# A change to a kernel

A Trainium2 kernel in raw Bass. Each change is traced through the code before it is run; then its result is given, and at the end why.

## The inputs

From the reference program:

~~~python
D_MODEL = 1024
BATCH = 1
SEQ = 256
DEPTH = 2
CHUNK = 64
Q_BLOCK = 128
N_A_LAYERS = DEPTH // 2
N_B_LAYERS = DEPTH - N_A_LAYERS
RWKV_HEAD = 64
RWKV_HEADS = D_MODEL // RWKV_HEAD
DECAY_LORA = 64
ICLR_LORA = 64
GATE_LORA = 160
LNX_EPS = 64e-5
MLA_HEADS = 16
QK_NOPE = 64
QK_ROPE = 32
V_HEAD = 64
Q_LORA = 384
KV_LORA = 256
ROPE_THETA = 10000.0
NEG_INF = -1e30
D_FF = 2816
CONV_W = 3
NORM_EPS = 1e-6
ROPE_THETA_2 = 500000.0
ROPE_FRACTION = 4
N_MIXERS = 2
DIFF_HEAD_DIM = 64
DIFF_HEADS = D_MODEL // (2 * DIFF_HEAD_DIM)
DIFF_V_DIM = 2 * DIFF_HEAD_DIM
DSA_HEAD_DIM = 64
DSA_HEADS = D_MODEL // DSA_HEAD_DIM
DSA_Q_RANK = D_MODEL // 4
IDX_HEADS = 8
IDX_DIM = 64
TOPK_MAX = 256
D_FF_2 = 4 * D_MODEL
N_DIFF_LAYERS = (DEPTH + 1) // 2
N_DSA_LAYERS = DEPTH // 2
_drawn_inputs = setup_inputs
def setup_inputs(seed=0):
    out = dict(first_inputs(seed))
    for name, value in second_inputs(seed + 1).items():
        if name != "x":
            out[name + "_2"] = value
    return out
def setup_inputs(seed=0):
    import zlib
    import numpy as np
    out = dict(_drawn_inputs(seed))
    spreads = {}
    factors = {'ffn_conv_b': 4.873,
     'a_w1': 6.473,
     'a_w2': 6.807,
     'norm_mix_2': 4.338,
     'norm_mlp_2': 3.507,
     'diff_q_norm_2': 8.0,
     'diff_k_norm_2': 8.0,
     'diff_lam_q1_2': 4.913,
     'diff_lam_k1_2': 8.0,
     'diff_subln_2': 5.899,
     'dsa_cq_norm_2': 7.153,
     'dsa_q_norm_2': 8.0,
     'dsa_k_norm_2': 8.0}
    for name, (base, spread) in spreads.items():
        noise = np.random.default_rng([zlib.crc32(name.encode()), seed]).standard_normal(out[name].shape)
        drawn = base * np.exp(spread * noise) if base else spread * noise
        out[name] = __import__('jax').numpy.asarray(drawn.astype(out[name].dtype))
    for name, factor in factors.items():
        out[name] = (out[name] * factor).astype(out[name].dtype)
    return out
~~~

## The kernel

This version passes the check below. Parts that the changes do not touch are left out, as marked.

~~~python
from contextlib import ExitStack
import math
import numpy as np
import concourse.bass as bass
from concourse import mybir
F32 = mybir.dt.float32
F32R = mybir.dt.float32r
I32 = mybir.dt.int32
ALU = mybir.AluOpType
ACT = mybir.ActivationFunctionType
AX_X = mybir.AxisListType.X
P = 128
T = 256
NT = T // P
D = 1024
KT = D // P
# ... lines 17 to 43 left out
ROWS = [("g0_res", D), ("g0_fres", D), ("g1_res", D), ("g1_fres", D), ("lnx_w", D), ("lnx_b", D),
# ... lines 45 to 58 left out
def program(nc, d, out_d):
    COL, NCOL = offsets(COLS)
    ROW, NROW = offsets(ROWS)
    CON, NCON = offsets(CONSTS)
    ctx = ExitStack()
    with ctx:
        place = {}
        free = [nc.sbuf_base + -nc.sbuf_base % 32]
        def sb(name, shape, dt=F32):
# ... lines 68 to 72 left out
        def sem(name):
            return ctx.enter_context(nc.semaphore(name))
        ps = ctx.enter_context(nc.psum_tensor("ps", [P, 8, 512], F32))
# ... lines 76 to 80 left out
        hT = sb("hT", [P, KT, T])
        xn = sb("xn", [P, NT, D])
        cols = sb("cols", [P, NCOL])
        rows = sb("rows", [P, NROW])
# ... lines 85 to 88 left out
        st = sb("st", [P, 256])
        gt = sb("gt", [P, 4 * 64])
        hs = sb("hs", [P, 16])
# ... lines 92 to 111 left out
        ident = cst("ident")
# ... lines 113 to 141 left out
        al_rdy = sem("al_rdy")
# ... lines 143 to 151 left out
        rms_rdy = sem("rms_rdy")
        xn_rdy = sem("xn_rdy")
        tp_rdy = sem("tp_rdy")
        hv_rdy = sem("hv_rdy")
        ha_rdy = sem("ha_rdy")
# ... lines 157 to 161 left out
        x_done = sem("x_done")
        f1_rdy = sem("f1_rdy")
# ... lines 164 to 167 left out
        gate_rdy = sem("gate_rdy")
# ... lines 169 to 183 left out
               "mm", "cpv", "cpa",
               "mean", "cen", "sqr", "rstd", "yn",
               "g", "gx", "cv", "bv"]}
# ... lines 187 to 192 stand in the diff
        hd_rdy = sem("hd_rdy")
        pre = {n: sem("at_" + n) for n in
               ["tsm", "src",
# ... lines 196 to 201 left out
                "o", "ov",
# ... lines 203 to 273 left out
        def tbank(name, i):
            if name == "n0":
                return i
# ... lines 277 to 283 stand in the diff
            ["lnxc0", "lnxc1", "lnxc2", "lnxc3", "ckv", "cq", "dq", "dk", "scq", "kidx", "sq", "sk"])}
        MG = {MI["ffn0"]: 0, MI["ffn1"]: 1}
        NI = {n: i for i, n in enumerate(["n0", "nf0", "n1", "nf1", "n2", "nm0", "n3", "nm1"])}
        def x_at(mi, t, half=1):
            return 4 * mi + 2 * t + half + 1
        INST = ["ffn0", "ffn1", "mlp0", "mlp1"]
# ... lines 290 to 321 left out
        S0 = {w: 2 * SPLIT[a_at[w]] for w in INST}
# ... lines 323 to 354 left out
        diag = dl[:, 0:T].rearrange("p (t n) -> p t n", t=NT)
# ... lines 356 to 413 left out
        def head_rows(i):
            return slice(CH * i, CH * i + CH)
# ... lines 416 to 421 stand in the diff
        c = Carve()
        m_q = c(3072).rearrange("p (t h n) -> p t h n", t=2, h=H)
# ... lines 424 to 546 left out
        def _(sp):
# ... lines 548 to 561 left out
            def ffn_loads(w, gate_up):
                n = INST.index(w)
                a0, g0 = a_at[w], G0[w]
# ... lines 565 to 641 left out
            sp.wait_ge(tp_rdy, 4 * (TI["o0"] + 1))
# ... lines 643 to 647 left out
            sp.wait_ge(m_rdy, 2 * (MI["ffn0"] + 1))
# ... lines 649 to 661 left out
            for t, half, o0, o1 in ((0, 1, 0, D), (1, 0, 0, 512), (1, 1, 512, D)):
                sp.wait_ge(x_done, x_at(7, t, half))
                sp.dma_start(od[:, t, o0:o1], x[:, t, o0:o1]).then_inc(out_done, 16)
            sp.wait_ge(out_done, 48)
        @block.tensor
        def _(pe):
# ... lines 668 to 670 left out
            def turn_heads(name, half):
                if name == "o2":
                    pe.wait_ge(xn_rdy, 2 * XN[name] + half + 1)
                else:
                    pe.wait_ge(pre["ov"], {"o1": 8, "o3": 32}[name] + 8 * half)
                if half == 0:
                    pe.wait_ge(pre["s"], {"o1": 16, "o2": 32, "o3": 48}[name])
                for t in range(NT):
                    for k in range(4 * half, 4 * half + 4):
# ... lines 680 to 682 left out
                        if t == 1 and k % 2:
                            last.then_inc(tp_rdy, 1)
            def turn16(name):
                for t in range(NT):
                    if name in XN:
                        pe.wait_ge(xn_rdy, 2 * XN[name] + t + 1)
                    for k in range(KT):
                        o = (k % 2) * T + t * P
                        dst = ps[:, tbank(name, k // 2), o:o + P]
                        if name in LATE:
                            if k == 0:
                                pe.wait_ge(x_done, x_at(NI[name] - 1, t, 1 - t))
# ... lines 695 to 700 stand in the diff
                            if t == 0 and k == KT - 1:
                                if name != "n0":
                                    keep(1, 0)
                        else:
                            last = nc.tensor.transpose(dst, xn[:, t, k * P:(k + 1) * P], ident)
                        if t == 1 and k % 2:
                            last.then_inc(tp_rdy, 1)
            def turn_tokens():
                rdy = 2 * XN["o0"]
                for c in range(NCK):
# ... lines 711 to 713 left out
                    for p in range(KT):
# ... lines 715 to 720 left out
                        if c == NCK - 1 and p % 2:
                            last.then_inc(tp_rdy, 1)
# ... lines 723 to 725 left out
            def keep(n, b):
                for _ in range(n):
                    mm(ps[:, b, 0:T], ident, con[:, 0:T], start=True, stop=True)
            def wait_hT(name):
                pe.wait_ge(hv_rdy, 4 * (TI[name] + 1))
                pe.wait_ge(ha_rdy, 4 * (TI[name] + 1))
# ... lines 732 to 749 left out
            def split_slot(a, banks, name=None, done=None, between=None, inside=None,
                           second_heads=None):
                n = A[a][0][2]
                for half in range(2):
                    ks = range(4 * half, 4 * half + 4)
                    pe.wait_ge(ah_rdy, 2 * SPLIT[a] + half + 1)
                    def product(t, left, right, start=False, stop=False, ready=None, ks=ks):
                        for k in ks:
                            if ready is not None and name and t == 0 and k % 2 == 0:
                                pe.wait_ge(ready, 4 * TI[name] + k // 2 + 1)
# ... lines 760 to 763 left out
                    if done is m_rdy and half == 1:
                        pe.wait_ge(al_rdy, 2 * SPLIT[a] + half + 1)
# ... lines 766 to 770 left out
                    if name and half == 0:
# ... lines 772 to 774 left out
                        pe.wait_ge(al_rdy, 2 * SPLIT[a] + 1)
# ... lines 776 to 783 left out
                    else:
# ... lines 785 to 790 left out
                        pe.wait_ge(al_rdy, 2 * SPLIT[a] + half + 1)
# ... lines 792 to 799 left out
            def out_proj(n):
                a = a_at["wo%d" % n]
                mi = MI["o%d" % n]
                if mi:
                    pe.wait_ge(x_done, x_at(mi - 1, 1))
                if n:
                    pe.wait_ge(pre["ov"], (None, 15, 23, 39)[n])
# ... lines 807 to 810 left out
                split_slot(a, banks, name, job_rdy, between, inside)
            def ffn(w, nf):
                n = INST.index(w)
# ... lines 814 to 823 stand in the diff
                                   hTh[:, k, :], start=(part is Ah and k == 0), stop=False)
                    for k in range(KT):
                        if k % 2 == 0:
                            pe.wait_ge(hv_rdy, 4 * TI[n_in] + k // 2 + 1)
                        for j in range(2):
# ... lines 829 to 834 stand in the diff
                    for j in range(2):
                        o = ps[:, 4 + 2 * half + j, :]
                        if j == 0:
                            pe.wait_ge(ah_rdy, ch * 2 + (S0[w] + half + 1))
# ... lines 839 to 846 left out
                        if j == 0:
                            pe.wait_ge(al_rdy, ch * 2 + (S0[w] + half + 1))
# ... lines 849 to 851 left out
                        if single and j == 0 and nf == 1:
                            last.then_inc(gate_rdy, 1)
                    last.then_inc(f1_rdy, 1)
                def second_pair(ch):
# ... lines 856 to 863 left out
                    pe.wait_ge(bl_rdy, ch * 2 + (2 * g0 + 1))
                    pe.wait_ge(h_rdy, ch * 2 + (2 * g0 + 1))
# ... lines 866 to 870 left out
                    pe.wait_ge(bl_rdy, ch * 2 + (2 * g0 + 2))
                    pe.wait_ge(h_rdy, ch * 2 + (2 * g0 + 2))
# ... lines 873 to 878 left out
                def second(ch, half, first_one=False, last_one=False):
                    pe.wait_ge(bl_rdy, ch * 2 + (2 * g0 + half + 1))
                    pe.wait_ge(h_rdy, ch * 2 + (2 * g0 + half + 1))
                    if first_one and MI[w]:
                        pe.wait_ge(x_done, x_at(MI[w] - 1, 1))
# ... lines 884 to 1126 left out
            for u, name in ORDER:
# ... lines 1128 to 1221 left out
                elif (u, name) == (7, "h2"):
                    gates_narrow((0, 1))
            need(6, "Y")
            gates_wide((2, 3))
            gates_narrow((2, 3))
# ... lines 1227 to 1233 stand in the diff
                pe.wait_ge(pre["tsm"], n)
                for k in range(kts):
                    for t in range(NT):
                        o = (k % 2) * T + t * P
                        last = nc.tensor.transpose(ps[:, b0 + k // 2, o:o + P],
                                                   src[:, t, k * P:(k + 1) * P], ident)
                last.then_inc(dn["turn"], 1)
            def down(i, b0, w, hi, lo, hi_rdy, lo_rdy):
                n0 = 0 if i == 0 else 4 * TI["n1"]
# ... lines 1243 to 1262 left out
            def up(j0, w, cols_, hi, lo, wh, wl, n):
# ... lines 1264 to 1295 left out
            def attend(layer, qt, kt, v, dv, softs, values=None, behind_first=None,
# ... lines 1297 to 1323 left out
                def out(h):
                    pe.wait_ge(pre["pte"], h0 + h + 1)
                    if h0 + h >= 2:
                        pe.wait_ge(pre["ov"], h0 + h - 1 + (diff and h in (1, 2)))
# ... lines 1328 to 1387 left out
            pe.wait_ge(job_out, J["qt1"][0] + 4)
            attend(0, lambda u: m_QT[0:QD, u, :], lambda u: m_KT[0:QD, u, :],
# ... lines 1390 to 1396 stand in the diff
            turn16("n2")
            def last_job(b):
                return max(j for j in range(J["din2"][0] + 2) if bank(j) == b)
            def turn_pairs(j, banks):
                for i, b in enumerate(banks):
                    for k in (2 * i, 2 * i + 1):
                        for t in range(NT):
                            o = (k % 2) * T + t * P
                            last = nc.tensor.transpose(ps[:, b, o:o + P],
                                                       d_p[:, j, t, k * P:(k + 1) * P], ident)
# ... lines 1407 to 1421 left out
            def values(part):
# ... lines 1423 to 1428 left out
                else:
                    pe.wait_ge(al_rdy, n + 1)
# ... lines 1431 to 1444 left out
            pe.wait_ge(al_rdy, n + 1)
# ... lines 1446 to 1522 left out
        def _(act):
            chain = [0]
            A_ = nc.scalar.activation
            def link(ins):
                chain[0] += 1
                ins.then_inc(act_c, 1)
                act.wait_ge(act_c, chain[0])
            eps = con[:, CON["eps"][0]:CON["eps"][0] + 1]
# ... lines 1531 to 1542 left out
            def norm(name):
                n = NI[name]
                for t in range(NT):
                    if n:
                        act.wait_ge(x_done, x_at(n - 1, t))
                    else:
                        act.wait_ge(x_in, 16 * (t + 1))
                    link(A_(xn[:, t, :], x[:, t, :], ACT.Square, accum_out=st[:, t:t + 1]))
                    A_(st[:, 2 + t:3 + t], st[:, t:t + 1], ACT.Sqrt, bias=eps, scale=1.0 / D
                       ).then_inc(rms_rdy, 1)
            def late_norm(name):
                for t in range(NT):
                    act.wait_ge(x_done, x_at(NI[name] - 1, t))
                    ins = A_(xn[:, t, :] if LATE[name] else junk, x[:, t, :], ACT.Square,
                             accum_out=st[:, t:t + 1])
                    if LATE[name] == 0:
                        ins.then_inc(rms_rdy, 1)
                        act.wait_ge(rms_rdy, 2 * NI[name] + t + 1)
                if LATE[name]:
                    link(ins)
                    A_(st[:, 2:4], st[:, 0:2], ACT.Sqrt, bias=eps, scale=1.0 / D).then_inc(rms_rdy, 2)
            def scaled(dst, p, t):
                return A_(dst, p, ACT.Copy, scale=st[:, 4 + t:5 + t])
            def turned(name, gain, gain2=None):
                n = TI[name]
                for k in range(4, 8):
                    act.wait_ge(tp_rdy, 4 * n + k // 2 + 1)
# ... lines 1570 to 1572 left out
                    if gain:
                        A_(hT[:, k, :], src, ACT.Copy, scale=col(gain, k)).then_inc(ha_rdy, 1)
                    else:
                        nc.scalar.copy(hT[:, k, :], src).then_inc(ha_rdy, 1)
            def head_root(name, i):
                root(name, st[:, 192 + 32 * i:224 + 32 * i], st[:, 128 + 32 * i:160 + 32 * i], HD, eps)
            def square(dst, src, at, ready=None):
                ins = A_(dst, src, ACT.Square, accum_out=hs[:, at:at + 1])
                if ready is None:
                    link(ins)
                else:
                    ins.then_inc(sq_rdy, 1)
                    act.wait_ge(sq_rdy, ready)
            def part_mean(dst, at):
                link(A_(hs[:, dst:dst + 1], hs[:, at:at + 1], ACT.Identity, bias=eps, scale=1.0 / D))
            def whole_root(dst, at, part):
                return A_(st[:, dst:dst + 1], hs[:, at:at + 1], ACT.Sqrt, bias=hs[:, part:part + 1],
                          scale=1.0 / D)
            def res_late_root(mi):
                for t, first, out in ((0, 1, 4), (1, 3, 0)):
                    act.wait_ge(m_rdy, 2 * mi + t + 1)
                    square(ps[:, out, :], ps[:, first, :], 4 * t, ready=2 * mi + t + 1)
                    part_mean(4 * t + 1, 4 * t)
                    act.wait_ge(wm_rdy, 2 * mi + t + 1)
                    square(ps[:, first - 1, :], ps[:, first - 1, :], 4 * t + 2)
                    whole_root(10 + t, 4 * t + 2, 4 * t + 1).then_inc(msd_rdy, 1)
            def first_halves(mi):
                for t in range(NT):
                    act.wait_ge(wm_rdy, 2 * mi + t + 1)
                    square(ps[:, 2 * t, :], ps[:, 2 * t, :], 4 * t)
                    part_mean(4 * t + 1, 4 * t)
            def res_norm(mi):
                def own(t):
# ... lines 1606 to 1625 stand in the diff
                    last = f(ps[:, bank(j) if b is None else b, :])
                last.then_inc(job_out, 1)
            def turned_split(name, gain=None, pairs_=range(4)):
                n = TI[name]
                for b in pairs_:
                    act.wait_ge(tp_rdy, 4 * n + b + 1)
                    if gain is None:
                        last = nc.scalar.copy(hTh[:, 2 * b:2 * b + 2, :].rearrange("p k t -> p (k t)"),
                                              ps[:, tbank(name, b), :])
                    for k in (2 * b, 2 * b + 1) if gain else ():
# ... lines 1636 to 1647 left out
            def round_a(w, ch, par, half):
                a0, g0 = a_at[w], G0[w]
                ap = (a0 + par) % 2
                act.wait_ge(a_loaded[ap], ch * 16 + (32 * ((a0 + par) // 2 + 1) - 16 * par))
                if not isinstance(ch, int) or ch >= 1:
                    act.wait_ge(f1_rdy, ch * 2 + (2 * g0 + half - 1))
                nc.scalar.copy(a_split(w, Ah, half), a_half(w, ap, half)).then_inc(ah_rdy, 1)
            def round_b(w, ch, par, half):
                g0 = G0[w]
                bp, n = (g0 + par) % 2, b_len(w)
                act.wait_ge(b_loaded[bp], ch * 16 + (32 * ((g0 + par) // 2 + 1) - 16 * par))
# ... lines 1659 to 1662 left out
            def ffn_start(w, half):
                act.wait_ge(*a_free[S0[w] + half - 2])
                round_a(w, 0, 0, half)
            def ffn(w, gelu, then=None, norm_name=None):
                g0 = G0[w]
                if gelu:
                    round_b(w, 0, 0, 0)
                def step(ch, par):
                    last = isinstance(ch, int) and ch == NCH[w] - 1
                    for half in range(2):
# ... lines 1673 to 1677 left out
                        if not gelu or not (start or end):
                            act.wait_ge(f1_rdy, n)
# ... lines 1680 to 1698 left out
                    if then == "sin" and isinstance(ch, int) and ch == NCH[w] - 2:
                        act.wait_ge(uq_in, 16)
                        for k in range(2):
                            nc.scalar.copy(s_uqh[:, k, :], s_uq[:, k, :]).then_inc(uq["hi"], 1)
# ... lines 1703 to 1760 left out
            for s in range(4):
                act.wait_ge(wk["az"], s + 1)
                for q in range(2):
                    last = A_(fm(aT)[:, 2 * s + q, :], ps[:, s, q * T:(q + 1) * T], ACT.Sigmoid,
                              bias=col("a0", 2 * s + q))
# ... lines 1766 to 1806 left out
            A_(eN, Lc, ACT.Exp, scale=-1.0).then_inc(wk["exp"], 1)
# ... lines 1808 to 1812 left out
            nc.scalar.copy(vxh[:, :, :], fm(MIXES[5][1])).then_inc(vp["xh"], 1)
# ... lines 1814 to 1823 left out
            nc.scalar.copy(bsum, ps[:, bank(J["bonus"][0]), 0:CH]).then_inc(wk["bsc"], 1)
# ... lines 1825 to 1835 left out
            for m in range(2):
                act.wait_ge(wk["bt"], m + 1)
                nc.scalar.copy(btk_at(m, 2), ps[:, 2 + m, :]).then_inc(wk["btc"], 1)
# ... lines 1839 to 1843 left out
            for u, name in ORDER:
# ... lines 1845 to 1851 left out
                nc.scalar.copy(dst, ps[:, lane_bank(u, name), 0:256]).then_inc(wk["cpa"], 1)
# ... lines 1853 to 1863 left out
            turned_split("o0")
# ... lines 1865 to 1867 left out
                round_slot(a_at["wo0"] + 1, half)
            first_halves(0)
# ... lines 1870 to 1876 stand in the diff
                act.wait_ge(rdy, n)
                nc.scalar.copy(MW[i][0], MW[i][1]).then_inc(dn["hi"], 1)
            act.wait_ge(f1_rdy, 2 * (G0["ffn0"] + NCH["ffn0"]))
            round_m(0, a_loaded[a_kvd], 32 * (a_at["kvd"] // 2 + 1))
            res_late_root(1)
            def head_roots(half):
                o = slice(4 * half, 4 * half + 4)
                by_tile = lambda c: st[:, c:c + 16].rearrange("p (t h) -> p t h", t=NT)[:, :, o]
                A_(by_tile(40), by_tile(24), ACT.Sqrt, bias=eps, scale=0.5 / HD
                   ).then_inc(pre["osd"], 1)
            def attend(layer, softs):
# ... lines 1888 to 1895 left out
                def squares(h):
                    act.wait_ge(pre["ov"], h0 + h + 1)
# ... lines 1898 to 1902 left out
                for u in range(16):
# ... lines 1904 to 1909 left out
                    A_(pr[:, i, 0:P], s_[:, (u0 + u) % 3, 0:P], ACT.Exp, bias=nm[:, 0:1],
                       scale=-1.0, accum_out=sm[:, 0:1])
                    A_(pr[:, i, P:384], s_[:, (u0 + u) % 3, P:384], ACT.Exp, bias=nm[:, 1:2],
                       scale=-1.0, accum_out=sm[:, 1:2]).then_inc(pre["e"], 1)
# ... lines 1914 to 1931 left out
            for b in range(4):
                act.wait_ge(tp_rdy, 4 * TI["n1"] + b + 1)
# ... lines 1934 to 1944 left out
            act.wait_ge(rs_rdy, LATE["n1"])
# ... lines 1946 to 1951 left out
            def latent(n, b0, dst, gain, kts):
                act.wait_ge(dn["turn"], n)
                for k in range(kts):
                    last = A_(dst[:, k, :], ps[:, b0 + k // 2, (k % 2) * T:(k % 2) * T + T], ACT.Copy,
                              scale=col(gain, k))
# ... lines 1957 to 1988 left out
            for s in range(8, 12):
                act.wait_ge(dn["kt"], s + 1)
                h = 2 * s - 8
                nc.scalar.copy(m_QT[0:QD, h:h + 2, :].rearrange("p h t -> p (h t)"),
                               ps[0:QD, turn_at(s), :]).then_inc(dn["qto"], 1)
            attend(0, m_soft)
            turned_split("o1")
            prime(ACT.Sqrt)
            for half in range(2):
                round_slot(a_at["wo1"] + 1, half)
            first_halves(2)
# ... lines 2000 to 2006 stand in the diff
            turned_split("n2", "n0_mix")
            round_slot(a_at["din"], 1)
            late_norm("n2")
            act.wait_ge(rs_rdy, LATE["n2"])
# ... lines 2011 to 2052 left out
            act.wait_ge(rs_rdy, LATE["n3"])
# ... lines 2054 to 2064 left out
            aside(1, 3, *[lambda p, k=k: A_(s_cqTh[:, k, :], p[:, k * T:(k + 1) * T], ACT.Copy,
                                            scale=col("cq_n", k)) for k in range(2)])
# ... lines 2067 to 2110 left out
        def _(pool):
            chain = [0]
            G = nc.gpsimd
            def link(ins):
                chain[0] += 1
                ins.then_inc(pool_c, 1)
                pool.wait_ge(pool_c, chain[0])
# ... lines 2118 to 2130 left out
            def empty_halves(qz, n):
                link(G.memset(pairs(qz)[64:128, :, 0, :], 0.0))
                G.memset(pairs(qz)[0:64, :, 1, :], 0.0).then_inc(qz_rdy, 1)
                pool.wait_ge(qz_rdy, n)
            def rest_slot(a, half):
                n = 2 * SPLIT[a] + half
                pool.wait_ge(al_rdy, n)
                pool.wait_ge(ah_rdy, n + 1)
                G.tensor_tensor(k_half(Al[:, half, :], a, 0), k_half(ringA[:, a % 2, :], a, half),
                                k_half(Ah[:, half, :], a, 0).bitcast(F32), ALU.subtract
                                ).then_inc(al_rdy, 1)
# ... lines 2142 to 2165 left out
            def group_norm(c):
# ... lines 2167 to 2169 left out
                G.tensor_tensor(groups(y), groups(y), bc(g, 2, 64), ALU.subtract).then_inc(wk["cen"], 1)
# ... lines 2171 to 2173 left out
                link(G.tensor_tensor(y, y, row("lnx_w")[:, 0:512], ALU.mult))
                G.tensor_tensor(y, y, chunk(vtok, c), ALU.add).then_inc(wk["yn"], 1)
# ... lines 2176 to 2194 left out
            pool.wait_ge(job_rdy, J["v2"][0] + 2)
            with_bonus(3, bv3).then_inc(wk["bv"], 1)
            for c in (1, 2):
# ... lines 2198 to 2203 stand in the diff
            pool.wait_ge(dn["hi"], 1)
# ... lines 2205 to 2210 stand in the diff
            pool.wait_ge(a_loaded[a_at["wo2"] % 2], 32 * (a_at["wo2"] // 2 + 1))
            pool.wait_ge(*a_free[2 * SPLIT[a_at["wo2"]] - 2])
            hi, wide = Ah[:, 0, :], k_half(ringA[:, a_at["wo2"] % 2, :], a_at["wo2"], 0)
            for o in range(0, 2048, 512):
                last = G.tensor_copy(hi[:, o:o + 512], wide[:, o:o + 512])
            last.then_inc(ah_rdy, 1)
            pool.wait_ge(al_rdy, 2 * SPLIT[a_at["wo2"]])
            pool.wait_ge(ah_rdy, 2 * SPLIT[a_at["wo2"]] + 1)
            for o in range(0, 2048, 256):
                last = G.tensor_tensor(Al[:, 0, o:o + 256], wide[:, o:o + 256],
                                       hi[:, o:o + 256].bitcast(F32), ALU.subtract)
            last.then_inc(al_rdy, 1)
            pool.wait_ge(x_done, x_at(MI["mlp0"], 1))
# ... lines 2224 to 2232 left out
        def _(dve):
            chain = [0]
            V = nc.vector
            def link(ins):
                chain[0] += 1
                ins.then_inc(dve_c, 1)
                dve.wait_ge(dve_c, chain[0])
            def late_scale(name):
                dve.wait_ge(rms_rdy, 2 * NI[name] + 2)
                if LATE[name]:
                    V.reciprocal(st[:, 4:6], st[:, 2:4]).then_inc(rs_rdy, 1)
# ... lines 2244 to 2246 left out
            def norm(name, tiles=range(NT)):
                for t in () if name in LATE else tiles:
                    dve.wait_ge(rms_rdy, 2 * NI[name] + t + 1)
                    link(V.reciprocal(st[:, 4 + t:5 + t], st[:, 2 + t:3 + t]))
                    V.tensor_scalar(diag[:, t, :], ident, st[:, 4 + t:5 + t], None, ALU.mult
                                    ).then_inc(xn_rdy, 1)
            def turned(name, gain, gain2=None):
                n = TI[name]
                for k in range(4):
                    dve.wait_ge(tp_rdy, 4 * n + k // 2 + 1)
# ... lines 2257 to 2266 left out
            def rest_part(w, part):
                o = slice(4 * part, 4 * part + 4)
                dve.wait_ge(ah_rdy, S0[w] + 1)
                return V.tensor_tensor(a_split(w, Al, 0)[:, o], a_half(w, a_at[w] % 2, 0)[:, o],
                                       a_split(w, Ah, 0)[:, o].bitcast(F32), ALU.subtract)
            def first_halves(mi):
                dve.wait_ge(rows_in, 16)
                dve.wait_ge(*a_free[2 * SPLIT[a_at["wo%d" % (mi // 2)]] + 1])
                for t in range(NT):
# ... lines 2276 to 2282 stand in the diff
                def root(t):
                    dve.wait_ge(msd_rdy, 2 * mi + t + 1)
                    link(V.reciprocal(st[:, 12 + t:13 + t], st[:, 10 + t:11 + t]))
# ... lines 2286 to 2291 stand in the diff
                summed(0, lo)
                summed(0, hi)
                dve.wait_ge(sq_rdy, 2 * mi + 2)
# ... lines 2295 to 2306 stand in the diff
                    return V.tensor_tensor(xn[:, t, o], mview(t)[:, o], row(gain)[:, o], ALU.mult)
                def root(t):
                    dve.wait_ge(msd_rdy, 2 * mi + t + 1)
                    link(V.reciprocal(st[:, 12 + t:13 + t], st[:, 10 + t:11 + t]))
                def summed(t, o):
                    V.scalar_tensor_tensor(x[:, t, o], xn[:, t, o], st[:, 12 + t:13 + t], x[:, t, o],
                                           ALU.mult, ALU.add).then_inc(x_done, 1)
                dve.wait_ge(rows_in, 16)
                dve.wait_ge(m_rdy, 2 * mi + 1)
                weighted(0, lo).then_inc(wm_rdy, 1)
                dve.wait_ge(sq_rdy, 2 * mi + 1)
                weighted(0, hi)
                dve.wait_ge(half_rdy, mi // 2 + 1)
# ... lines 2320 to 2322 left out
                dve.wait_ge(sq_rdy, 2 * mi + 2)
# ... lines 2324 to 2328 left out
                dve.wait_ge(x_done, x_at(mi, 1))
            def res_plain(mi, name=None):
                if name:
                    late_scale(name)
                for t in range(NT):
                    if t == 0 or not name:
                        dve.wait_ge(m_rdy, 2 * mi + t + 1)
                    for o0, o1 in ((0, D),) if t == 0 else ((0, 512), (512, D)):
                        if t and name:
                            if o0:
                                dve.wait_ge(m_rdy, 2 * mi + 2)
                            else:
                                dve.wait_ge(half_rdy, {"nm0": 3, "nm1": 4}[name])
# ... lines 2342 to 2347 left out
                        ins.then_inc(x_done, (o1 - o0) // 512)
                dve.wait_ge(x_done, x_at(mi, 1))
# ... lines 2350 to 2364 left out
            def rest_slot(a, half):
                dve.wait_ge(ah_rdy, 2 * SPLIT[a] + half + 1)
                V.tensor_tensor(k_half(Al[:, half, :], a, 0), k_half(ringA[:, a % 2, :], a, half),
                                k_half(Ah[:, half, :], a, 0).bitcast(F32), ALU.subtract
                                ).then_inc(al_rdy, 1)
            def rest_a(w, ch, par, half):
                dve.wait_ge(ah_rdy, ch * 2 + (S0[w] + half + 1))
                V.tensor_tensor(a_split(w, Al, half), a_half(w, (a_at[w] + par) % 2, half),
                                a_split(w, Ah, half).bitcast(F32), ALU.subtract).then_inc(al_rdy, 1)
# ... lines 2374 to 2380 left out
            def ffn(w, layer=None, then=None):
                g0 = G0[w]
# ... lines 2383 to 2393 left out
                def single_at(ch, half):
                    if isinstance(ch, int) and ch + half == 0:
                        return ps[:, 0:2, 0:T]
                    if isinstance(ch, int) and ch == NCH[w] - 1 and half:
                        return ps[:, 6:8, T:2 * T]
                    return None
                def conv(ch, half):
                    cw, cb = "conv_w%d" % layer, "conv_b%d" % layer
# ... lines 2402 to 2416 stand in the diff
                    V.scalar_tensor_tensor(o[:, 1:T], gate[:, 0:T - 1], colx(cw, f + F), o[:, 1:T],
                                           ALU.mult, ALU.add).then_inc(wk["cv"], 1)
                    dve.wait_ge(wk["cv"], n + 1)
                    V.scalar_tensor_tensor(o[:, 2:T], gate[:, 0:T - 2], colx(cw, f), o[:, 2:T],
                                           ALU.mult, ALU.add).then_inc(gc_rdy, 1)
                def step(ch, par):
                    last = isinstance(ch, int) and ch == NCH[w] - 1
                    for half in range(2):
# ... lines 2425 to 2437 left out
                        if layer is None:
                            wid = 2 * T
                            if single_at(ch, half) is None:
                                sums(ch, half, hsum)
                            else:
                                dve.wait_ge(lo_rdy, lo_at(ch, half))
                            V.scalar_tensor_tensor(ht.rearrange("p (j t) -> p j t", j=2), hsum, 0.0, hsum,
# ... lines 2445 to 2453 stand in the diff
                        if not isinstance(ch, int) or ch >= 1:
                            dve.wait_ge(b_used, b_used_at(w, ch + -1, half))
# ... lines 2456 to 2657 left out
            def gate(c):
# ... lines 2659 to 2715 left out
            link(V.tensor_tensor(y3, y3, row("lnx_w")[:, 0:512], ALU.mult))
            dve.wait_ge(wk["bv"], 1)
            link(V.tensor_tensor(y3, y3, bv3, ALU.add))
            gate(3)
            rest_slot(a_at["wo0"], 0)
            turned_split("o0")
            rest_slot(a_at["wo0"], 1)
# ... lines 2723 to 2730 stand in the diff
                dve.wait_ge(*((dn["hi"], 1), (dn["hq"], 1), *((dn["hi"], j) for j in (2, 3, 4, 5)))[i])
                V.tensor_tensor(MW[i][2], MW[i][1], MW[i][0].bitcast(F32), ALU.subtract
                                ).then_inc(dn["lo"], 1)
            res_late(1, "g0_fres")
            rest_m(0)
            def head_scales(half):
                o = slice(4 * half, 4 * half + 4)
                by_tile = lambda c: st[:, c:c + 16].rearrange("p (t h) -> p t h", t=NT)[:, :, o]
                dve.wait_ge(pre["osd"], half + 2)
                link(V.reciprocal(by_tile(24), by_tile(40)))
# ... lines 2741 to 2747 left out
            def attend(layer, dv, softs, scale, add):
# ... lines 2749 to 2751 left out
                def out(h):
# ... lines 2753 to 2759 left out
                    ins.then_inc(pre["ov"], 1)
# ... lines 2761 to 2874 left out
            for q in range(4):
                if q % 2 == 0:
                    heads_out(2 * q, m_KT, 4 * q)
                for t in range(NT):
                    dve.wait_ge(job_out, J["qu"][0] + 2 * q + t + 1)
                    c1, s1 = bc(cos1[:, t, :], 1, 4), bc(sin1[:, t, :], 1, 4)
                    hs = slice(4 * q, 4 * q + 4)
                    rotate(m_q[:, t, hs, 64:80], m_q[:, t, hs, 80:96], (c1, s1, s1, c1),
                           quarters(m_rt[:, 256 * t:256 * t + 256], 4, 16), done=dn["rope"])
            dve.wait_ge(job_out, J["qt1"][0] + 4)
            attend(0, 64, m_soft, 1.0 / math.sqrt(QD), cst("amask"))
            turned_split("o1")
            dve.wait_ge(al_rdy, 2 * SPLIT[a_at["wo1"]] + 2)
# ... lines 2888 to 2895 stand in the diff
            def heads(src, t=None):
                if t is None:
# ... lines 2898 to 2970 left out
            dve.wait_ge(al_rdy, 2 * SPLIT[a_at["wo2"]] + 1)
# ... lines 2972 to 3140 left out
~~~

## The check

Each version is built for the chip and then run in the instruction-level simulator with its race detector on. The run must end, and the outputs must be finite and agree with the reference within bounds. A version can fail by a data race, a semaphore race, a deadlock, NaN or inf, wrong values, a read of memory that it has not written, or a refusal by the build. The simulator fills memory that was never written with NaN and refuses most reads of bytes that still belong to an earlier tile. The race detector takes semaphore waits and drains, with what follows from them, as order. Queue order serves between TensorE's matmuls and transposes, except in the row-tile case below; on another engine it does not order a compute instruction's write after an earlier compute instruction's read, whatever the distance. It also counts as data races, when nothing orders them, two engines on one PSUM bank and 32-partition quadrant, reads included; two matmuls from different row tiles of one tiling mode into one bank and quadrant; and two Pool instructions in which different Q7 cores both read or both write the same 16 partitions, the cores being counted from each operand's start partition. A wait on an engine's compute instruction covers its earlier compute instructions. Most reads of SBUF or PSUM bytes last written under another tensor's name are refused, padding included.

## Change 1, to the kernel above

~~~diff
--- before.py
+++ after.py
@@ -187,6 +187,8 @@
         pool_c = sem("pool_c")
         qz_rdy = sem("qz_rdy")
         rs_rdy = sem("rs_rdy")
+        hm_rdy = sem("hm_rdy")
+        rb = {n: sem("rb_" + n) for n in ["one", "al", "diag", "ps", "sb"]}
         uq_in = sem("uq_in")
         uq = {n: sem("uq_" + n) for n in ["hi", "lo", "cl"]}
         hd_go = sem("hd_go")
@@ -277,7 +279,7 @@
             return 4 + (i + {"n2": J["din"][0], "n3": J["sin"][0]}.get(name, 0)) % 4
         TI = {n: i for i, n in enumerate(["n0", "o0", "nf0", "n1", "o1", "nf1", "n2", "o2", "nm0",
                                           "n3", "o3", "nm1"])}
-        LATE = {"n1": 1, "n2": 2, "n3": 3, "nm0": 0, "nm1": 0}
+        LATE = {"nf0": 0, "n1": 1, "nf1": 0, "n2": 2, "n3": 3, "nm0": 0, "nm1": 0}
         XN = {n: i for i, n in enumerate([n for n in TI if n not in ("o1", "o3", *LATE)])}
         MI = {n: i for i, n in enumerate(["o0", "ffn0", "o1", "ffn1", "o2", "mlp0", "o3", "mlp1"])}
         SD = {n: i for i, n in enumerate(
@@ -416,6 +418,9 @@
         hsum = xnflat[:, 512:1024].rearrange("p (j t) -> p j t", j=2)
         gup = xnflat[:, 1536:2048].rearrange("p (j t) -> p j t", j=2)
         ht = xnflat[:, 0:512]
+        rbc, rdiag, unity = (rows[:, ROW["lnx_w"][0] + o:ROW["lnx_w"][0] + o + n]
+                             for o, n in ((0, T), (T, T), (2 * T, P)))
+        rbc2 = rbc.unsqueeze(1).to_broadcast([P, 2, T])
         gc = xnflat[:, 512:1024].rearrange("p (g n) -> p g n", g=2)
         ge = xnflat[:, 1024:1536].rearrange("p (g n) -> p g n", g=2)
         junk = xnflat[:, 1024:2048]
@@ -695,6 +700,8 @@
                             elif t and k == KT // 2:
                                 pe.wait_ge(x_done, x_at(NI[name] - 1, t))
                             last = nc.tensor.transpose(dst, x[:, t, k * P:(k + 1) * P], ident)
+                            if t == 0 and k == KT - 1 and name in ("nf0", "nf1"):
+                                keep(1, 0)
                         elif name in NI:
                             last = mm(dst, x[:, t, k * P:(k + 1) * P], diag[:, t, :],
                                       start=True, stop=True)
@@ -814,10 +821,13 @@
                 g0 = G0[w]
                 def first_of_all():
                     pe.wait_ge(ah_rdy, S0[w] + 1)
-                    pe.wait_ge(al_rdy, S0[w] + 1)
                     for k in range(KT):
                         if k % 2 == 0:
                             pe.wait_ge(ha_rdy, 4 * TI[n_in] + k // 2 + 1)
+                        if nf == 1 and k == 0:
+                            pe.wait_ge(rb["al"], n + 1)
+                        elif k == (4 if nf == 1 else 0):
+                            pe.wait_ge(al_rdy, S0[w] + 1)
                         for part in (Ah, Al):
                             for j in range(2):
                                 mm(ps[:, j, 0:T], part[:, 0, k * T + j * P:k * T + j * P + P],
@@ -829,6 +839,10 @@
                             last = mm(ps[:, j, 0:T], Ah[:, 0, k * T + j * P:k * T + j * P + P],
                                       hTl[:, k, :], start=False, stop=(k == KT - 1))
                     last.then_inc(f1_rdy, 1)
+                    if nf == 1:
+                        pe.wait_ge(rb["one"], n + 1)
+                        pe.wait_ge(rb["diag"], n + 1)
+                        mm(ps[:, 2, 0:T], unity, rdiag, start=True, stop=True).then_inc(rb["ps"], 1)
                 def first(ch, half, single=False):
                     if not isinstance(ch, int) or g0 + ch >= 1:
                         pe.wait_ge(h_rdy, ch * 2 + (2 * g0 + half - 1))
@@ -1227,7 +1241,7 @@
             need(7, "Y")
             turn_tokens()
             out_proj(0)
-            keep(7, 7)
+            keep(1, 7)
             turn16("nf0")
             ffn("ffn0", 1)
             def small_turn(b0, src, kts, n):
@@ -1390,7 +1404,7 @@
                    lambda t, h: m_v[:, t, h * 64:(h + 1) * 64], 64, m_soft,
                    behind_first=lambda: last_queries(3), tail=lambda: turn_heads("o1", 0))
             out_proj(1)
-            keep(7, 7)
+            keep(1, 7)
             turn16("nf1")
             ffn("ffn1", 1)
             keep(6, 7)
@@ -1606,20 +1620,17 @@
                     act.wait_ge(m_rdy, 2 * mi + t + 1)
                     square(ps[:, 2 * t, :], ps[:, 2 * t + 1, :], 4 * t + 2, ready=2 * mi + t + 1)
                     whole_root(10 + t, 4 * t + 2, 4 * t + 1).then_inc(msd_rdy, 1)
-                def summed(t, half):
-                    o = slice(512 * half, 512 * half + 512)
-                    act.wait_ge(x_done, x_at(mi, t, half))
-                    square(xn[:, t, o], x[:, t, o], 8 + 4 * t + 2 * half)
-                    if half:
-                        whole_root(2 + t, 10 + 4 * t, 9 + 4 * t).then_inc(rms_rdy, 1)
-                    else:
-                        part_mean(9 + 4 * t, 8 + 4 * t)
                 own(0)
-                summed(0, 0)
                 own(1)
-                summed(0, 1)
-                summed(1, 0)
-                summed(1, 1)
+                whole(mi, 0)
+            def whole(mi, t):
+                act.wait_ge(x_done, x_at(mi, t, 1))
+                square(xn[:, t, :], x[:, t, :], 8 + t)
+                A_(st[:, 2 + t:3 + t], hs[:, 8 + t:9 + t], ACT.Sqrt, bias=eps, scale=1.0 / D
+                   ).then_inc(rms_rdy, 1)
+            def spread_root(n):
+                act.wait_ge(rb["ps"], n + 1)
+                nc.scalar.copy(rbc, ps[:, 2, 0:T]).then_inc(rb["sb"], 1)
             def job(j, *copies, b=None):
                 act.wait_ge(job_rdy, j + 1)
                 for f in copies:
@@ -1870,7 +1881,9 @@
             ffn_start("ffn0", 0)
             res_norm(0)
             turned_split("nf0", "g0_ffn")
+            whole(MI["o0"], 1)
             ffn_start("ffn0", 1)
+            spread_root(0)
             ffn("ffn0", True)
             prime(ACT.Sqrt)
             def round_m(i, rdy, n):
@@ -2000,7 +2013,9 @@
             ffn_start("ffn1", 0)
             res_norm(2)
             turned_split("nf1", "g1_ffn")
+            whole(MI["o1"], 1)
             ffn_start("ffn1", 1)
+            spread_root(1)
             ffn("ffn1", True, "din")
             prime(ACT.Sqrt)
             res_late_root(3)
@@ -2198,6 +2213,8 @@
                 group_norm(c)
             pool.wait_ge(wk["cs"], 1)
             pool.wait_ge(cols_in, 16)
+            pool.wait_ge(tp_rdy, 4 * (TI["o0"] + 1))
+            G.memset(unity, 1.0).then_inc(rb["one"], 1)
             pool.wait_ge(h_rdy, 4)
             head_gains()
             pool.wait_ge(a_loaded[a_qd], 32 * (a_at["qd"] // 2 + 1))
@@ -2205,6 +2222,8 @@
             G.tensor_copy(MW[1][0], MW[1][1]).then_inc(dn["hq"], 1)
             for half in range(2):
                 rest_slot(a_at["wo1"], half)
+            pool.wait_ge(pre["ov"], 16)
+            G.memset(unity, 1.0).then_inc(rb["one"], 1)
             pool.wait_ge(x_done, x_at(MI["ffn1"], 1))
             empty_halves(d_QZ, 1)
             pool.wait_ge(ah_rdy, 2 * SPLIT[a_at["wo2"]])
@@ -2276,7 +2295,7 @@
                     V.tensor_tensor(xn[:, t, 0:512], ps[:, 2 * t, :],
                                     row(("g0_res", None, "g1_res")[mi])[:, 0:512], ALU.mult
                                     ).then_inc(wm_rdy, 1)
-            def res_norm(mi, gain, following, w):
+            def res_norm(mi, gain, w):
                 lo, hi = slice(0, 512), slice(512, D)
                 def weighted(t, o):
                     return V.tensor_tensor(xn[:, t, o], mview(t)[:, o], row(gain)[:, o], ALU.mult)
@@ -2286,6 +2305,7 @@
                 def summed(t, o):
                     V.scalar_tensor_tensor(x[:, t, o], xn[:, t, o], st[:, 12 + t:13 + t], x[:, t, o],
                                            ALU.mult, ALU.add).then_inc(x_done, 1)
+                rest_part(w, 0).then_inc(rb["al"], 1)
                 dve.wait_ge(sq_rdy, 2 * mi + 1)
                 link(weighted(0, hi))
                 root(0)
@@ -2295,12 +2315,16 @@
                 link(weighted(1, hi))
                 root(1)
                 summed(1, lo)
-                norm(following, [0])
                 summed(1, hi)
                 dve.wait_ge(x_done, x_at(mi, 1))
-                rest_part(w, 0)
-                norm(following, [1])
                 rest_part(w, 1).then_inc(al_rdy, 1)
+            def root_diagonals(name):
+                dve.wait_ge(rms_rdy, 2 * NI[name] + 2)
+                link(V.reciprocal(st[:, 4:6], st[:, 2:4]))
+                for t in range(NT):
+                    last = V.tensor_scalar(rdiag[:, t * P:(t + 1) * P], ident, st[:, 4 + t:5 + t],
+                                           None, ALU.mult)
+                last.then_inc(rb["diag"], 1)
             def res_late(mi, gain):
                 lo, hi = slice(0, 512), slice(512, D)
                 def weighted(t, o):
@@ -2402,15 +2426,19 @@
                     f = ch * 2 + half
                     o, n = gc[:, half, :], ch * 4 + (4 * g0 + 2 * half + 1)
                     direct = single_at(ch, half)
+                    gate = gup[:, 0, :]
                     if direct is None:
-                        gate = gup[:, 0, :]
                         sums(ch, half, gup)
+                        ins = V.tensor_tensor(gup, gup, rbc2, ALU.mult)
+                    elif ch:
+                        dve.wait_ge(gate_rdy, INST.index(w) + 1)
+                        ins = V.tensor_tensor(gate, direct[:, 0, :], rbc, ALU.mult)
                     else:
-                        gate = direct[:, 0, :]
-                        if ch:
-                            dve.wait_ge(gate_rdy, INST.index(w) + 1)
-                        else:
-                            dve.wait_ge(f1_rdy, 2 * g0 + 1)
+                        dve.wait_ge(f1_rdy, 2 * g0 + 1)
+                        dve.wait_ge(rb["sb"], INST.index(w) + 1)
+                        ins = V.tensor_tensor(gup, direct, rbc2, ALU.mult)
+                    ins.then_inc(hm_rdy, 1)
+                    dve.wait_ge(hm_rdy, ch * 2 + (2 * g0 + half + 1))
                     V.tensor_scalar(o, gate, colx(cw, f + 2 * F), colx(cb, f), ALU.mult, ALU.add
                                     ).then_inc(wk["cv"], 1)
                     dve.wait_ge(wk["cv"], n)
@@ -2445,9 +2473,10 @@
                                                    ALU.max, ALU.mult).then_inc(ht_rdy, 1)
                         else:
                             wid = T
-                            direct = single_at(ch, half)
-                            up = gup[:, 1, :] if direct is None else direct[:, 1, :]
-                            if direct is not None:
+                            up = gup[:, 1, :]
+                            if last and half:
+                                up = single_at(ch, half)[:, 1, :]
+                                link(V.tensor_tensor(ge[:, half, :], ge[:, half, :], rbc, ALU.mult))
                                 dve.wait_ge(f1_rdy, n)
                             V.tensor_tensor(ht[:, 0:T], ge[:, half, :], up, ALU.mult
                                             ).then_inc(ht_rdy, 1)
@@ -2723,8 +2752,9 @@
             rest_slot(a_at["wo0"] + 1, 0)
             first_halves(0)
             rest_slot(a_at["wo0"] + 1, 1)
-            res_norm(0, "g0_res", "nf0", "ffn0")
+            res_norm(0, "g0_res", "ffn0")
             turned_split("nf0", "g0_ffn")
+            root_diagonals("nf0")
             ffn_start("ffn0", 1)
             ffn("ffn0", 0)
             def rest_m(i):
@@ -2888,8 +2918,9 @@
             rest_slot(a_at["wo1"] + 1, 0)
             first_halves(2)
             rest_slot(a_at["wo1"] + 1, 1)
-            res_norm(2, "g1_res", "nf1", "ffn1")
+            res_norm(2, "g1_res", "ffn1")
             turned_split("nf1", "g1_ffn")
+            root_diagonals("nf1")
             ffn_start("ffn1", 1)
             ffn("ffn1", 1, "din")
             res_late(3, "g1_fres")
~~~

### Trace

1. The hunks in order.
   - New semaphores `hm_rdy` and `rb_one/al/diag/ps/sb`.
   - `LATE` gains `nf0` and `nf1`, which changes `XN`.
   - `rbc` (256 columns), `rdiag` (256) and `unity` (128) are views of row `lnx_w` in `rows`; `rbc2` is a broadcast of `rbc`.
   - `turn16` gains `keep(1, 0)` in its late branch.
   - `first_of_all` splits its `Al` wait and adds a matmul into bank 2.
   - `keep(7, 7)` becomes `keep(1, 7)` twice.
   - ACT `res_norm` loses `summed`; `whole` and `spread_root` appear and are called in both layers.
   - Pool adds two memsets of `unity`.
   - DVE `res_norm` drops `norm` and moves `rest_part(w, 0)` forward; `root_diagonals` is new.
   - `conv` scales by `rbc`; the product takes `up` from `gup`, or scales `ge` first.

2. `XN` and `xn_rdy`. Before, `n0, o0, nf0, nf1, o2` had indices 0 to 4. Now `n0, o0, o2` have 0, 1, 2. The two `norm(following, ...)` pairs that gave four increments are gone, so the `o2` base falls from 8 to 4, matching its `2 * XN[name]`. `turn_tokens` keeps `2 * XN["o0"]` = 2. The counts agree.

3. `turn16("nf0")`: `NI` is 1, so mi = 0. For t=0 the wait is `x_at(0,0,1)` = 2; for t=1, k=0 it is `x_at(0,1,0)` = 3; at k=4 it is 4. DVE issues `summed(0,lo)`, `(0,hi)`, `(1,lo)`, `(1,hi)`, giving 1, 2, 3, 4, so each read of `x` is covered. For `nf1`, mi = 2 and the values are 10, 11, 12. Transposes go to banks 4 to 7 by `tbank`.

4. Does `keep(1, 0)` hit bank 0 while somebody reads it? It follows the wait for x_done 2. ACT's `own(0)` writes bank 0 and reads bank 1 before `sq_rdy`; DVE waits on `sq_rdy` and `msd_rdy` before `summed(0, ...)`, and `weighted(0, hi)` is linked. Tile 1 lives in banks 2 and 3. Nothing remains on bank 0.

5. `whole(mi, 0)` writes `xn[:, 0, :]` after x_done 2, when DVE's reads of that tile are over; `whole(mi, 1)` waits for 4. Each makes a linked square, then a root of `hs[:, 8+t]` with scale 1/D and bias eps. `rms_rdy` rises by two per norm as before: 4 for `nf0`, which is `2 * NI + 2`. DVE's wait covers both xn writes, so later writes to `gc` (512:1024) and `gup` (1536:2048) are ordered.

6. Is there a cycle? ACT runs own(0), own(1), whole(0), `turned_split`, whole(1), `ffn_start(...,1)`, `spread_root`. DVE runs `rest_part`, the sums, `turned_split`, `root_diagonals`. `whole(0)` needs only x_done 2, which needs own(0). `turned_split` needs PE transposes, which need x_done alone. `root_diagonals` needs both roots and nothing from PE beyond the transposes. PE then takes `rb["diag"]`, ACT copies bank 2, and DVE's first `conv` takes `rb["sb"]`. The chain is acyclic.

7. `rest_part(w, 0)` moved ahead of tile 0's sums. Can PE still be reading `Al[:, 0]`? It waits `ah_rdy >= S0 + 1`, which ACT gives in `ffn_start(...,0)` after `a_free[S0 - 2]`, issued before ACT's `res_norm`. `rest_slot` leans on the same `ah_rdy` for the same buffer. The entries of `a_free` are left out. It writes k 0 to 3 and increments `rb["al"]`; PE waits `n + 1` at k=0 and `al_rdy` at k=4, where `rest_part(w, 1).then_inc(al_rdy, 1)` has finished k 4 to 7. With nf other than 1, the wait stays at k=0.

8. Bank 2. The matmul follows `turn16`, which saw x_done 4, so ACT's `own(1)` and DVE's reads of banks 2 and 3 are over. ACT alone reads it in `spread_root`. PE's `second` can reuse it only after `h_rdy`, which depends on `conv(0,0)`, which waits on `rb["sb"]`. `first(0,1)` writes banks 6 and 7. No conflict.

9. The product: `unity` [128,128] as stationary and `rdiag` [128,256] as moving give every output row the value r_t at column t, with r from `V.reciprocal(st[:, 4:6], st[:, 2:4])`, linked. Both operands are fp32 SBUF, like `ident` and `con`; output is 256 fp32 columns, inside one bank.

10. Who writes the `lnx_w` bytes? Pool's memset waits for `tp_rdy >= 4 * (TI["o0"] + 1)` = 8, all token transposes finished, so the group norms that read `row("lnx_w")[:, 0:512]` are behind it. DVE writes `rdiag` and ACT writes `rbc` later still. The second memset waits for `pre["ov"]` 16, the full count that `turn_heads("o1", 1)` takes, and `rb["one"]` reaches 2 for ffn1's `n + 1`. That a second memset exists suggests layer 1 reuses the bytes; those lines, and the loads after SP's own `tp_rdy` wait, are left out.

11. `conv` counts. `hm_rdy` gets one per half: ch=0 waits 1 then 2; ch=5 in ffn0 waits 11 and 12; ffn1 starts at `2*g0+1`. `wk["cv"]` has the same once-per-half shape. For ch=0, half=0, `elif ch` is false, so the last branch waits for `f1_rdy` and `rb["sb"]`, then multiplies `ps[:, 0:2, 0:T]` by [P,2,T] `rbc2`: one PSUM input, one SBUF input, legal. The Trainium skill says a same-engine read-after-write needs a semaphore; the `hm_rdy` wait supplies it.

12. Does the in-place multiply read unfinished `sums`? The old next instruction read `gate` from `gup`, and the MLP path reads all of `hsum` right after, so `sums` must end synchronised.

13. Last half, last ch: `gate` is bank 6 times `rbc` into `gup[:, 0, :]`, after `gate_rdy`. The previous half's readers of `gup[:, 0, :]` end at the `gc_rdy` increment, ahead of the GELU result DVE needed. `up` is raw bank 7, so `ge` is multiplied by `rbc` and linked, then `f1_rdy` is awaited. The result is ge·r·up, as required. For (0,0), `up` is now scaled `gup[:, 1, :]`; every middle half already read it there, so no later `sums` may precede the product.

14. Values: scaling is per token along the free dimension, and the convolution shifts already scaled gates. Gain is applied per feature in `turned_split`, so deferring r is exact apart from rounding. `st[:, 2:4]` is not rewritten by the next norm until ACT has passed `rb["ps"]`, after DVE's read.

15. Weighing: no fault follows from printed lines. The riskiest new access is the reuse of `lnx_w` columns, closed at the first memset by `pool.wait_ge(tp_rdy, 4 * (TI["o0"] + 1))`; next is the earlier `Al` write, guarded by `ah_rdy`. The remaining doubt lies in unprinted users of that row. The forecast is a pass.

Verdict before the run: it passes the check (chance of passing: 77 in 100).

### Result

The version passed the check. It also gave the right result on a Trainium2 chip.

## Why change 1 passed

A near version failed with a data race:

~~~text
RaceCondition: Single-core race (core 0)
WRITE(hT_53) without proper synchronization with prior op WRITE(hTx_68) which is Activation instruction #137, but this WRITE is only synchronized with Activation instructions through #135.
Prior Instruction I-7961 : ACT TensorCopy wait:S[tp_rdy]>=6 out=[dt.float32r@hTx_68_set+5760:[[10496, 128], [1, 512]]] in=[dt.float32@ps_set+2560:[[4096, 128], [1, 512]]]  update:S[ha_rdy]++1
Current Instruction I-9614 :  PL Memset wait:S[tp_rdy]>=8 out=[dt.float32@hT_53_set+512:[[2048, 128], [1, 128]]] mode=Const constant=1065353216  update:S[rb_one]++1
~~~

From that version to this one:

~~~diff
--- before.py
+++ after.py
@@ -419,5 +419,6 @@
         gup = xnflat[:, 1536:2048].rearrange("p (j t) -> p j t", j=2)
         ht = xnflat[:, 0:512]
-        rbc, rdiag, unity = hT[:, 0, :], hT[:, 1, :], hT[:, 2, 0:P]
+        rbc, rdiag, unity = (rows[:, ROW["lnx_w"][0] + o:ROW["lnx_w"][0] + o + n]
+                             for o, n in ((0, T), (T, T), (2 * T, P)))
         rbc2 = rbc.unsqueeze(1).to_broadcast([P, 2, T])
         gc = xnflat[:, 512:1024].rearrange("p (g n) -> p g n", g=2)
@@ -840,5 +841,5 @@
                     last.then_inc(f1_rdy, 1)
                     if nf == 1:
-                        pe.wait_ge(rb["one"], 1)
+                        pe.wait_ge(rb["one"], n + 1)
                         pe.wait_ge(rb["diag"], n + 1)
                         mm(ps[:, 2, 0:T], unity, rdiag, start=True, stop=True).then_inc(rb["ps"], 1)
@@ -2222,4 +2223,6 @@
             for half in range(2):
                 rest_slot(a_at["wo1"], half)
+            pool.wait_ge(pre["ov"], 16)
+            G.memset(unity, 1.0).then_inc(rb["one"], 1)
             pool.wait_ge(x_done, x_at(MI["ffn1"], 1))
             empty_halves(d_QZ, 1)
~~~

The easiest place to break was Pool's `G.memset(unity, 1.0)`. Its only wait naming the transposes is `pool.wait_ge(tp_rdy, 4 * (TI["o0"] + 1))`, that is 8. That count comes from TensorE. It says that the token transposes are done, not that their results have been copied out of PSUM.

The near version shows the cost. With `unity` at `hT[:, 2, 0:P]`, the memset (I-9614, `hT_53`) met an ACT TensorCopy into `hTx_68` (I-7961), which waits for `tp_rdy` 6 and increments `ha_rdy`. The two names share bytes. That copy is likely the second one of `turned_split("o0")`. Pool was ordered with Activation only through #135, and the copy is #137. The message reports the missing order: the memset must come after the earlier write to the same bytes, and its wait on `tp_rdy`, which fed that write, did not supply this.

The passing version keeps the same `tp_rdy` wait, but `rbc, rdiag, unity = (rows[:, ROW["lnx_w"][0] + o:...` moves the bytes to `rows`, away from ACT's copies into `hTx_68`. `unity` takes columns 512 to 639 of `lnx_w`; the printed group norm reads, `row("lnx_w")[:, 0:512]`, stop before it. Other uses of those columns are left out; the clean run covers them.

The trace in hindsight. The forecast was right. Step 10 decided it, on partly wrong bytes: it protects `unity` by placing the group norms that read `row("lnx_w")[:, 0:512]` before the memset, but `unity` starts at column 512. Those reads cover `rbc` and `rdiag`. It also never separates TensorE's `tp_rdy` from ACT's copies, the hazard of the near version.

Step 11 is false in "`wk["cv"]` has the same once-per-half shape": each half increments it twice, hence `ch * 4` and waits for `n` and `n + 1`. `hm_rdy` does rise once per half.

Steps 7, 10 and 12 lean on left-out lines: `a_free`, the loads and other users of the row, and the body of `sums`. The pass settles these doubts for the simulator, and the chip gave the right result.

To carry over. When a change puts a scratch operand into bytes of an existing buffer, list every engine that writes or reads those bytes under any tensor name, and check that the new writer is ordered after that engine's own completion, by semaphore waits or drains or what follows from them, not only after the transposes that fed it.
